# A change to a kernel

A Trainium2 kernel in raw Bass. Each change is traced through the code before it is run; then its result is given, and at the end why.

## The inputs

From the reference program:

~~~python
D_MODEL = 2048
BATCH = 1
SEQ = 256
DEPTH = 1
N_MIXERS = 2
EPS = 1e-6
ML_HEADS = 8
ML_DQK = 128
ML_DV = 256
ML_CHUNK = 64
GATE_CAP = 15.0
SW_HEADS = 32
SW_KV_HEADS = 4
SW_HEAD_DIM = 64
SW_WINDOW = 128
SW_BLOCK = 128
D_FF = 5632
CONV_WIDTH = 3
kernel_name = "hybrid_mlstm_swa_convffn_adaln"
_drawn_inputs = setup_inputs
def setup_inputs(seed: int = 0) -> dict:
    key = jax.random.key(seed)
    ks = jax.random.split(key, 24)
    D, F = D_MODEL, D_FF
    H = ML_HEADS
    ml_in = 2 * H * ML_DQK + 2 * H * ML_DV + 2 * H
    sw_in = (SW_HEADS + 2 * SW_KV_HEADS) * SW_HEAD_DIM
    def nrm(k, shape, scale):
        return jax.random.normal(k, shape, jnp.float32) * scale
    f_bias = jnp.linspace(3.0, 6.0, H, dtype=jnp.float32)
    gate_bias = jnp.concatenate([nrm(ks[4], (H,), 0.1), f_bias + nrm(ks[5], (H,), 0.1)])
    return {
        "x": nrm(ks[0], (BATCH, SEQ, D), 1.0),
        "c": nrm(ks[1], (BATCH, D), 1.0),
        "l0_w_mod": nrm(ks[2], (D, 6 * D), 0.5 * D ** -0.5),
        "l0_b_mod": nrm(ks[3], (6 * D,), 0.01),
        "l0_w_in": nrm(ks[6], (D, ml_in), D ** -0.5),
        "l0_gate_bias": gate_bias,
        "l0_h_norm": 1.0 + nrm(ks[7], (H * ML_DV,), 0.02),
        "l0_w_out": nrm(ks[8], (H * ML_DV, D), (H * ML_DV) ** -0.5),
        "l0_w_up": nrm(ks[9], (D, 2 * F), D ** -0.5),
        "l0_conv_w": nrm(ks[10], (CONV_WIDTH, 2 * F), CONV_WIDTH ** -0.5),
        "l0_conv_b": nrm(ks[11], (2 * F,), 0.01),
        "l0_w_down": nrm(ks[12], (F, D), F ** -0.5),
        "l1_w_mod": nrm(ks[13], (D, 6 * D), 0.5 * D ** -0.5),
        "l1_b_mod": nrm(ks[14], (6 * D,), 0.01),
        "l1_w_qkv": nrm(ks[15], (D, sw_in), D ** -0.5),
        "l1_q_norm": 1.0 + nrm(ks[16], (SW_HEAD_DIM,), 0.02),
        "l1_k_norm": 1.0 + nrm(ks[17], (SW_HEAD_DIM,), 0.02),
        "l1_sinks": nrm(ks[18], (SW_HEADS,), 1.0),
        "l1_w_out": nrm(ks[19], (SW_HEADS * SW_HEAD_DIM, D), (SW_HEADS * SW_HEAD_DIM) ** -0.5),
        "l1_w_up": nrm(ks[20], (D, 2 * F), D ** -0.5),
        "l1_conv_w": nrm(ks[21], (CONV_WIDTH, 2 * F), CONV_WIDTH ** -0.5),
        "l1_conv_b": nrm(ks[22], (2 * F,), 0.01),
        "l1_w_down": nrm(ks[23], (F, D), F ** -0.5),
    }
def setup_inputs(seed=0):
    import zlib
    import numpy as np
    out = dict(_drawn_inputs(seed))
    spreads = {}
    factors = {'l0_b_mod': 4.938, 'l0_h_norm': 78.974, 'l0_conv_b': 87.613}
    for name, (base, spread) in spreads.items():
        noise = np.random.default_rng([zlib.crc32(name.encode()), seed]).standard_normal(out[name].shape)
        drawn = base * np.exp(spread * noise) if base else spread * noise
        out[name] = __import__('jax').numpy.asarray(drawn.astype(out[name].dtype))
    for name, factor in factors.items():
        out[name] = (out[name] * factor).astype(out[name].dtype)
    return out
~~~

## The kernel

This version passes the check below. Parts that the changes do not touch are left out, as marked.

~~~python
import concourse.bass as bass
from concourse import mybir
from contextlib import ExitStack
def hybrid_mlstm_convffn_adaln_kernel(nc, x_d, c_d, w_mod, b_mod, w_in, gate_bias, h_norm, w_out,
                                      w_up, conv_w, conv_b, w_down, out_d):
    f32 = mybir.dt.float32
    f32r = mybir.dt.float32r
    ALU = mybir.AluOpType
    ACT = mybir.ActivationFunctionType
    ds = bass.ds
    P = 128
    SEQ, D = x_d.shape[1], x_d.shape[2]
    TB = SEQ // P
    KT = D // P
    H = gate_bias.shape[0] // 2
    DV = h_norm.shape[0] // H
    DK = (w_in.shape[1] - 2 * H * DV - 2 * H) // (2 * H)
    F = w_down.shape[0]
    FT = F // P
    COL_K, COL_V, COL_O, COL_G = H * DK, 2 * H * DK, 2 * H * DK + H * DV, 2 * H * DK + 2 * H * DV
    EPS, GATE_CAP = 1e-6, 15.0
    QUARTER = 512
    UNIT = D
    HALF = UNIT // 2
    assert (TB, KT, DK, DV, H) == (2, 16, 128, 256, 8) and FT == 44
    K_FIRST = 6
    PAIRS = (K_FIRST // 2, (KT - K_FIRST) // 2)
    PASS = ([("V", j) for j in range(4)] + [("O", j) for j in range(4)]
            + [("K", 0), ("K", 1), ("Q", 0), ("Q", 1)],
            [("K", 0), ("K", 1), ("Q", 0), ("Q", 1)]
            + [(kind, j) for j in range(4) for kind in "VO"])
    STRIPS = len(PASS[0])
    V_PASS1 = STRIPS * PAIRS[0]
    V_VO = V_PASS1 + 4 * PAIRS[1]
    V_OUT = V_PASS1 + STRIPS * PAIRS[1]
    STRIP_COL = {"K": COL_K, "Q": 0, "V": COL_V, "O": COL_O}
    U_OUT = V_OUT // 2
    CHUNKS = [16, 16, 12]
    U_UP, U_DOWN, u = [], [], U_OUT + 16
    for n in CHUNKS:
        U_UP.append(u)
        U_DOWN.append(u + 2 * n)
        u += 3 * n
    N_UNITS = u
    F_TILE = [0, 16, 32]
    OUT_ORDER = [(0, 0), (0, 1), (0, 2), (1, 0), (1, 1), (1, 2), (0, 3), (1, 3)] \
        + [(q, g) for q in (2, 3) for g in range(4)]
    U_LAST = N_UNITS - CHUNKS[2] // 4
    PAIR0 = F_TILE
    V_UP = 2 * U_UP[0]
    SUMS_AT = (7, 11)
    FIRST_HALVES = [2 * r for r in range(4)] + [2 * r + 1 for r in range(4)]
    C_SH1, C_SC1, C_G1, C_SH2, C_SC2, C_G2 = (D * n for n in range(6))
    MOD_ORDER = [C_SC1, C_SH1, C_G1, C_SC2, C_SH2, C_G2]
    M0_COLS, M1_COLS = K_FIRST * P, (KT - K_FIRST) * P
    WIDE = (85, 128)
    MODS_ALONE = 2 * KT
    MOD_SLOT = [V_PASS1 + p for p in (5, 7, 8, 10, 12, 13, 15, 17, 18)] \
        + [V_VO + e for e in (0, 1, 3, 4, 6, 8, 9, 11, 13, 14, 16, 18, 19, 21, 23, 24, 26, 28, 29, 31, 33, 34,
                              36, 38)] \
        + [V_OUT + f for f in (2, 4, 5, 7, 9, 10, 12, 13, 15, 17, 19, 21, 23, 26, 28)]
    assert len(MOD_SLOT) == 3 * KT
    MOD_WIDE = 2 * KT
    WIDE_LOADS = KT // 4
    V_SIX, K_THREE = 48, 6
    MOD_USES = K_THREE // 2 + (MOD_WIDE - K_THREE + 1) // 3
    MOD_LOAD = [V_PASS1 + 5, V_PASS1 + 6] + [max(V_PASS1 + 6, p + 11) for p in MOD_SLOT[:K_THREE]] \
# ... lines 68 to 74 stand in the diff
    KQ_TURN = [PAIRS[1] * (s + 1) + 1 for s in range(4)]
    KQ_COPY = [r + 2 for r in KQ_TURN]
    with ExitStack() as ctx:
        def sem(name):
            return ctx.enter_context(nc.semaphore(name))
        KB = 1024
        BASE = (nc.sbuf_base + 63) // 64 * 64
        def place(name, shape, offset, dt=f32):
            return nc.alloc_sbuf_tensor_at(name, shape, dt, offset=BASE + offset)
        raw = place("raw", [P, 4, UNIT], 0)
        mod_third = place("mod_third", [P, UNIT], 24 * KB)
        mod_raw = place("mod_raw", [P, 2, UNIT], 32 * KB)
        m0 = place("m0", [P, 8, 2 * M0_COLS], 0)
        m1 = [place(f"m1_{s}", [P, M1_COLS], (104 if s < 3 else 32) * KB + 4 * M1_COLS * (s % 3))
              for s in range(6)]
        w_hi = place("w_hi", [P, 4, HALF], 48 * KB, f32r)
        w_lo = place("w_lo", [P, 4, HALF], 64 * KB, f32r)
        acc = place("acc", [P, 2, D], 80 * KB)
        g_bc = place("g_bc", [P, D], 96 * KB)
        m_bc = [place(f"m_bc{h}", [P, SEQ], ROW_KB[h] * KB) for h in range(H)]
        x = place("x", [P, TB, D], 104 * KB)
        hm = place("hm", [P, KT, 2, SEQ], 120 * KB, f32r)
        hm_hi, hm_lo = hm[:, :, 0, :], hm[:, :, 1, :]
        hm_full = place("hm_full", [P, KT, 2, SEQ], 120 * KB)
        xnT = hm_full[:, :, 1, :]
        mod_wide = place("mod_wide", [P, 2, D], 136 * KB)
        o_acc = place("o_acc", [P, H, TB, DV], 152 * KB)
        o_hi = place("o_hi", [P, KT * SEQ], 152 * KB, f32r)
        act_hi = place("act_hi", [P, 16 * SEQ], 152 * KB, f32r)
        xn0 = place("xn0", [P, TB, D], 152 * KB)
        v = place("v", [P, H, TB, DV + 1], 168 * KB)
        o_lo = place("o_lo", [P, KT * SEQ], 168 * KB, f32r)
        act_lo = place("act_lo", [P, 16 * SEQ], 168 * KB, f32r)
        V_END = 168 * KB + 4 * H * TB * (DV + 1)
        kq = place("kq", [P, 2 * H, SEQ], V_END)
        sq_junk = place("sq_junk", [P, TB * QUARTER], 185 * KB)
        kq_rows = kq[:].rearrange("p f (t d) -> p f t d", t=TB)
        ss_quarter = place("ss_quarter", [P, TB, 5], 192 * KB)
        rstd_diag = place("rstd_diag", [P, TB, P], 193 * KB)
        tail = V_END + 16 * KB
        c_rows = place("c_rows", [KT, P], 96 * KB)
        hn_rows = place("hn_rows", [KT, P], 96 * KB + 512)
        cv_rows = place("cv_rows", [2 * FT, 4, P], 194 * KB)
        weights = place("weights", [P, 384], 104 * KB)
        probs = place("probs", [P, 384], 104 * KB + 1536)
        gated = place("gated", [P, TB, DV], 107 * KB)
        o_sig = place("o_sig", [P, TB, DV], 109 * KB)
        h_junk = place("h_junk", [P, TB, DV], 113 * KB)
        a_em = place("a_em", [P, 4, H], 115 * KB)
        F_ROW0, G_ROWS = 32, 32 + H
        g_sum = place("g_sum", [G_ROWS, SEQ], 113 * KB)
        th = place("th", [G_ROWS, SEQ], 114 * KB)
        e_row = place("e_row", [H, SEQ], 113 * KB)
        neg_lf = place("neg_lf", [H, SEQ], 115 * KB)
        neg_b = place("neg_b", [H, SEQ], 116 * KB)
        a_row = place("a_row", [H, SEQ], 117 * KB)
        neg_m = place("neg_m", [H, SEQ], 118 * KB)
        em_row = place("em_row", [H, SEQ], 119 * KB)
        y_acc = place("y_acc", [P, TB, D], 184 * KB)
        conv_gate = place("conv_gate", [P, 2, SEQ], 80 * KB)
        conv_val = place("conv_val", [P, 2, SEQ], 82 * KB)
        act_full = place("act_full", [P, 2, SEQ], 84 * KB)
        up_sum = place("up_sum", [P, 2, SEQ], 86 * KB)
        ident = place("ident", [P, P], tail)
        ones = place("ones", [P, P], tail + 512)
        wg = place("wg", [P, 4, 4, 4 * H], tail + 2 * KB, f32r)
        ones_r = place("ones_r", [P, P], tail + KB, f32r)
        g1_hi = place("g1_hi", [P, QUARTER], 116 * KB, f32r)
        g1_lo = place("g1_lo", [P, QUARTER], 118 * KB, f32r)
        g2_hi = place("g2_hi", [P, D], 32 * KB, f32r)
        g2_lo = place("g2_lo", [P, D], 40 * KB, f32r)
        hm_first = place("hm_first", [P, 2, SEQ], tail + 2 * KB)
        still = place("still", [P, 2 * P], tail + KB)
        c_wide = place("c_wide", [P, KT // 4 + 1, P], V_END)
        wg_raw = place("wg_raw", [P, KT, 2 * H], tail + 5 * KB)
        m_row = place("m_row", [H, SEQ], tail + 5 * KB)
        ones_row = place("ones_row", [H, SEQ], tail + 4 * KB)
        y_tmp = place("y_tmp", [P, TB, QUARTER], tail + 2 * KB)
        cT = place("cT", [P, KT], tail + 6144)
        hnT = place("hnT", [P, KT], tail + 6208)
# ... lines 155 to 161 left out
        ps = ctx.enter_context(nc.psum_tensor("ps", [P, 8, 512], f32))
# ... lines 163 to 221 left out
        scores_made = sem("scores_made")
        masked = sem("masked")
        exp_made, probs_made, pv_done = sem("exp_made"), sem("probs_made"), sem("pv_done")
# ... lines 225 to 283 left out
        def head_at(e, offset):
            h, rest = divmod(e - offset, E_HEAD)
            return h if rest == 0 and 0 <= h < H else None
        def wait_from_1(engine, semaphore, count):
            if count > 0:
                engine.wait_ge(semaphore, count)
# ... lines 290 to 446 left out
        def _(pool):
# ... lines 448 to 468 left out
            nc.gpsimd.tensor_scalar(ms, ss, 1.0 / D, EPS, ALU.mult, ALU.add).then_inc(ms_made, 1)
# ... lines 470 to 488 left out
            def mask(h):
                pool.wait_ge(exp_made, 2 * h + 2)
                own = weights[:].rearrange("p (b t) -> p b t", b=3)[:, 0:3:2, :]
                nc.gpsimd.affine_select(out=own, in_=own, compare_op=ALU.is_ge, fill=0.0, base=0,
                                        pattern=[[0, 2], [1, P]], channel_multiplier=-1)\
                         .then_inc(masked, 1)
            def head(h):
# ... lines 496 to 499 left out
                nc.gpsimd.tensor_scalar(o_sig[:], o_sig[:], 0.5, 0.5, ALU.mult, ALU.add)\
# ... lines 501 to 530 left out
            for n, tiles in enumerate(CHUNKS):
                with pool.Fori(0, tiles // 2) as i:
                    for k in range(2):
# ... lines 534 to 537 left out
                        nc.gpsimd.tensor_tensor(act_full[:, k, :], conv_gate[:, k, :],
                                                conv_val[:, k, :], ALU.mult).then_inc(prod_made, 1)
# ... lines 540 to 545 left out
        def _(act):
# ... lines 547 to 719 left out
            def attend(e):
                gates(e)
                h = head_at(e, E_PV + 2)
                if h is not None:
# ... lines 724 to 727 left out
                h = head_at(e, E_SCORES + 1)
                if h is not None:
                    if h == 0:
                        act.wait_ge(aem_made, 2)
                    wait_from_1(act, probs_made, h)
                    act.wait_ge(m_bc_in[h], 16)
                    nc.scalar.activation(weights[:, 0:SEQ], m_bc[h][:], ACT.Exp,
                                         bias=a_em[:, 0, h:h + 1], scale=-1.0).then_inc(exp_made, 1)
                    nc.scalar.activation(weights[:, SEQ:SEQ + P], m_bc[h][:, P:SEQ], ACT.Exp,
                                         bias=a_em[:, 1, h:h + 1], scale=-1.0).then_inc(exp_made, 1)
                h = head_at(e, E_PV + 1)
                if h is not None:
                    act.wait_ge(pv_done, h + 1)
# ... lines 741 to 743 left out
                    for t in range(TB):
                        nc.scalar.activation(h_junk[:, t, :], ps[:, 2 + t, 0:DV], ACT.Square,
                                             scale=float(DV) ** -0.5, accum_out=h_ss[:, t:t + 1])\
                                 .then_inc(h_ss_made, 1)
                h = head_at(e, E_HT + 1)
                if h is not None:
# ... lines 750 to 755 left out
                b, rest = divmod(e - E_GATE + 2, E_HEAD)
# ... lines 757 to 761 left out
                b, rest = divmod(e - E_GATE - 1, E_HEAD)
# ... lines 763 to 772 left out
            def squares(q, t):
# ... lines 774 to 776 left out
                nc.scalar.activation(sq_junk[:, t * QUARTER:(t + 1) * QUARTER],
                                     x[:, t, q * QUARTER:(q + 1) * QUARTER], ACT.Square,
                                     scale=float(D) ** -0.5, accum_out=ss_quarter[:, t, q:q + 1])\
# ... lines 780 to 789 left out
            for f in range(33):
# ... lines 791 to 812 left out
                if f == 18:
                    nc.scalar.preload_act_table_set("silu_and_others")
                    act.wait_ge(scores_made, H)
# ... lines 816 to 932 left out
        def _(dve):
# ... lines 934 to 945 left out
            def add_mod(m, tile, plus=0):
# ... lines 947 to 952 left out
                nc.vector.scalar_tensor_tensor(out=part, in0=src,
                                               scalar=cT[:, ds(tile, 1)], in1=part,
                                               op0=ALU.mult, op1=ALU.add).then_inc(mod_done, 1)
# ... lines 956 to 959 left out
            def add_m0(i):
# ... lines 961 to 965 left out
                for j in m0_adds(i):
# ... lines 967 to 969 left out
                    nc.vector.scalar_tensor_tensor(out=part, in0=m0[:, i % 8, j * M0_COLS:(j + 1) * M0_COLS],
                                                   scalar=cT[:, rt + j:rt + j + 1], in1=part,
                                                   op0=ALU.mult, op1=ALU.add).then_inc(m0_used, 1)
            def add_m1(i):
# ... lines 974 to 977 left out
                nc.vector.scalar_tensor_tensor(out=part, in0=m1[i % 6][:],
                                               scalar=cT[:, i % KT:i % KT + 1], in1=part,
                                               op0=ALU.mult, op1=ALU.add).then_inc(m1_used, 1)
            def modulate_lo(n, first, last):
                for k in range(first, last):
                    dve.wait_ge(hm_hi_made, n * KT + k + 1)
                    nc.vector.tensor_scalar(xnT[:, k, :], xnT[:, k, :], scale_p[:, k:k + 1],
                                            shift_p[:, k:k + 1], ALU.mult, ALU.add)\
                             .then_inc(hm_scaled, 1)
                    dve.wait_ge(hm_scaled, n * KT + k + 1)
                    nc.vector.tensor_tensor(hm_lo[:, k, :], xnT[:, k, :],
                                            hm_hi[:, k, :].bitcast(f32), ALU.subtract)\
                             .then_inc(hm_made, 1)
            for n in range(2):
                nc.vector.memset(acc[:, n, :], 0.0).then_inc(acc_cleared, 1)
            nc.vector.memset(gate_b15, 0.0).then_inc(gb_scaled, 1)
            dve.wait_ge(gb_in, 32)
            dve.wait_ge(gb_scaled, 1)
            for rows in (slice(0, H), slice(F_ROW0, G_ROWS)):
                nc.vector.tensor_scalar(gate_b15[rows, :], gate_b[rows, :], 1.0 / GATE_CAP, None, ALU.mult)\
                         .then_inc(gb_scaled, 1)
            dve.wait_ge(params_made, 1)
            dve.wait_ge(consts_made, 4)
            for j in range(KT // 4 + 1):
                rt = min(4 * j, KT - 2)
                nc.vector.tensor_scalar(c_wide[:, j, :], ones[:], cT[:, rt:rt + 1], None,
                                        ALU.mult).then_inc(c_wide_made, 1)
            for i in range(16):
                add_m0(i)
            dve.wait_ge(pair_summed, 1)
            nc.vector.tensor_copy(shift_p[:, 0:2], shift_pair()).then_inc(pair_taken, 1)
            dve.wait_ge(sc_made, 1)
            dve.wait_ge(pair_taken, 1)
            dve.wait_ge(xT_copied, K_FIRST // 2)
            for k in range(2):
                nc.vector.tensor_scalar(hm_first[:, k, :], xnT[:, k, :], scale_p[:, k:k + 1],
                                        shift_p[:, k:k + 1], ALU.mult, ALU.add).then_inc(hm_scaled, 1)
                if k == 0:
                    split_lo(0)
                dve.wait_ge(hm_scaled, k + 1)
                dve.wait_ge(hm_hi_made, k + 1)
                nc.vector.tensor_tensor(hm_lo[:, k, :], hm_first[:, k, :], hm_hi[:, k, :].bitcast(f32),
                                        ALU.subtract).then_inc(hm_made, 1)
            split_lo(1)
            dve.wait_ge(sc_made, 2)
            modulate_lo(0, 2, 4)
            split_lo(2)
            modulate_lo(0, 4, K_FIRST)
            dve.wait_ge(xT_copied, KT // 2)
            for p in range(V_PASS1):
                split_lo(p + 3)
                if 1 <= p <= 2 * KT:
                    add_m1(p - 1)
                if p == V_PASS1 - 1:
                    dve.wait_ge(sc_made, 4)
                    modulate_lo(0, K_FIRST, K_FIRST + 4)
            def gates(e):
                if e == -4:
                    dve.wait_ge(g_low, 1)
                    nc.vector.tensor_tensor(g_sum[:], g_sum[:], ps[0:G_ROWS, 2, SEQ:2 * SEQ], ALU.add)\
                             .then_inc(g_added, 1)
                    dve.wait_ge(g_added, 1)
                    nc.vector.tensor_tensor(g_sum[:], g_sum[:], ps[0:G_ROWS, 2, 0:SEQ], ALU.add)\
                             .then_inc(g_added, 1)
                if e == -1:
                    dve.wait_ge(lf_made, 1)
                    dve.wait_ge(consts_made, 4)
                    nc.vector.tensor_tensor_scan(neg_b[:], ones_row[:], neg_lf[:], 0.0, ALU.mult,
                                                 ALU.add).then_inc(b_made, 1)
                    dve.wait_ge(b_made, 1)
                    nc.vector.scalar_tensor_tensor(out=a_row[:], in0=th[0:H, :], scalar=GATE_CAP,
                                                   in1=neg_b[:], op0=ALU.mult, op1=ALU.add)\
                             .then_inc(a_made, 1)
                    dve.wait_ge(a_made, 1)
                    nc.vector.tensor_tensor_scan(m_row[:], a_row[:], a_row[:], 0.0, ALU.max, ALU.max)\
                             .then_inc(m_made, 1)
                    dve.wait_ge(m_made, 1)
                    nc.vector.tensor_tensor(neg_m[:], neg_b[:], m_row[:], ALU.subtract)\
                             .then_inc(nm_made, 1)
            for p in range(V_PASS1, V_VO):
                split_lo(p + 3)
                k = K_FIRST + 4 + 2 * (p - V_PASS1)
                if k < KT:
                    modulate_lo(0, k, k + 2)
# ... lines 1062 to 1075 stand in the diff
                    dve.wait_ge(h_ss_made, 2 * h + 2)
                    wait_from_1(dve, h_scale_made, h)
                    for t in range(TB):
                        nc.vector.scalar_tensor_tensor(out=h_ms[:, t:t + 1], in0=den_sq[:, t:t + 1],
# ... lines 1080 to 1085 stand in the diff
                    dve.wait_ge(sig_made, h + 1)
                    wait_from_1(dve, hT_ready, h)
                    for t in range(TB):
                        nc.vector.scalar_tensor_tensor(out=gated[:, t, :], in0=ps[:, 2 + t, 0:DV],
                                                       scalar=h_scale[:, t:t + 1], in1=o_sig[:, t, :],
                                                       op0=ALU.mult, op1=ALU.mult)\
                                 .then_inc(gated_made, 1)
                b, rest = divmod(e - E_GATE + 1, E_HEAD)
                if rest == 0 and 0 <= b < 4:
                    dve.wait_ge(g1_hi_made, b + 1)
                    nc.vector.tensor_tensor(g1_lo[:], acc[:, 0, b * QUARTER:(b + 1) * QUARTER],
                                            g1_hi[:].bitcast(f32), ALU.subtract).then_inc(g1_made, 1)
                h = head_at(e, E_HT + 1)
                if h is not None:
                    dve.wait_ge(o_hi_made, 2 * h + 2)
                    for j in range(2):
                        k = 2 * h + j
                        nc.vector.scalar_tensor_tensor(out=o_lo[:, k * SEQ:(k + 1) * SEQ],
                                                       in0=ps[:, 0, j * SEQ:(j + 1) * SEQ],
                                                       scalar=hnT[:, k:k + 1],
                                                       in1=o_hi[:, k * SEQ:(k + 1) * SEQ].bitcast(f32),
                                                       op0=ALU.mult, op1=ALU.subtract)\
                                 .then_inc(o_made, 1)
            for p in range(V_VO, V_OUT):
                split_lo(p + 3)
                attend(p - V_VO)
                add_due_mods(p)
            def scale_y(yq, unit_end):
                bank = 4 + 2 * (yq % 2)
                dve.wait_ge(half_done, 2 * unit_end + 2)
                dve.wait_ge(g_copied, 4)
                for t in range(TB):
                    dve.wait_ge(x_added, 2 * yq + t + 1)
                    nc.vector.tensor_tensor(y_tmp[:, t, :], ps[:, bank + t, :],
                                            g_bc[:, yq * QUARTER:(yq + 1) * QUARTER], ALU.mult)\
                             .then_inc(y_scaled, 1)
            last_cols = slice(3 * QUARTER, 4 * QUARTER)
            def gate_raw(v):
                if v % 2 == 0:
                    dve.wait_ge(raw_in[v // 2 % 4], 16 * ((v - V_OUT) // 8 + 1))
                half = raw_half(v)
                for j in range(2):
                    part = half[:, j * QUARTER:(j + 1) * QUARTER]
                    nc.vector.tensor_tensor(part, part, g_bc[:, last_cols], ALU.mult).then_inc(raw_gated, 1)
            def gate_y():
                dve.wait_ge(g_copied, 8)
                dve.wait_ge(y_taken, 2 * 8)
                for t in range(TB):
                    nc.vector.tensor_tensor(y_acc[:, t, last_cols], y_acc[:, t, last_cols],
                                            g_bc[:, last_cols], ALU.mult).then_inc(y_gated, 1)
            def finish_last():
                for t in range(TB):
                    if t == 0:
                        dve.wait_ge(y_last, 2)
                    else:
                        dve.wait_ge(half_done, 2 * N_UNITS)
                    dve.wait_ge(x_added, 2 * 7 + t + 1)
                    for c0, c1 in last_parts(3, t):
                        part = x[:, t, 3 * QUARTER + c0:3 * QUARTER + c1]
                        nc.vector.tensor_tensor(part, part, ps[:, 2 + t, c0:c1], ALU.add).then_inc(x_added, 1)
            def finish(q):
                part = slice(q * QUARTER, (q + 1) * QUARTER)
                dve.wait_ge(g_copied, 8)
                for t in range(TB):
                    if t == 0:
                        dve.wait_ge(half_done, 2 * (U_DOWN[2] + 3 * q + 3))
                    dve.wait_ge(x_added, 2 * (4 + q) + t + 1)
                    nc.vector.tensor_tensor(y_tmp[:, t, :], ps[:, 2 * (q % 2) + t, :], g_bc[:, part],
                                            ALU.mult).then_inc(y_scaled, 1)
                    dve.wait_ge(y_scaled, 4 + 2 * (4 + q) + t + 1)
                    nc.vector.tensor_tensor(x[:, t, part], x[:, t, part], y_tmp[:, t, :], ALU.add)\
                             .then_inc(x_added, 1)
            for f in range(31):
                if f < 29:
                    split_lo(V_OUT + f + 3)
                else:
                    first_lo(f - 29)
                attend(V_OUT + f - V_VO)
                if f in (14, 16, 24):
                    q = (14, 16, 24).index(f)
# ... lines 1166 to 1168 left out
            for t in range(TB):
# ... lines 1170 to 1174 left out
                nc.vector.tensor_tensor(y_tmp[:, t, :], ps[:, 6 + t, :], g_bc[:, last], ALU.mult)\
# ... lines 1176 to 1183 left out
            for t in range(TB):
                nc.vector.tensor_scalar(rstd_diag[:, t, :], ident[:], rstd[:, t:t + 1], None, ALU.mult)\
                         .then_inc(diag_made, 1)
            def normalise(k):
                dve.wait_ge(z_made, k + 1)
                nc.vector.tensor_tensor(xnT[:, k, :], xnT[:, k, :], ps[:, 0, 0:SEQ], ALU.mult)\
# ... lines 1190 to 1209 left out
            def add_g2(tile, plus):
# ... lines 1211 to 1213 left out
                nc.vector.scalar_tensor_tensor(out=acc[:, 1, :], in0=mod_raw[:, 0, :],
                                               scalar=cT[:, ds(tile + plus, 1)], in1=acc[:, 1, :],
                                               op0=ALU.mult, op1=ALU.add).then_inc(mod_done, 1)
# ... lines 1217 to 1220 left out
            def convolve(n, r, i):
# ... lines 1222 to 1226 left out
                nc.vector.scalar_tensor_tensor(out=buf[:, 1:SEQ], in0=total[:, 0:SEQ - 1],
                                               scalar=cvT[:, ds(col + 2 * FT, 1)],
                                               in1=buf[:, 1:SEQ], op0=ALU.mult, op1=ALU.add)\
                         .then_inc(tap1_made, 1)
                dve.wait_ge(tap1_made, 4 * i + w + 1)
                nc.vector.scalar_tensor_tensor(out=buf[:, 2:SEQ], in0=total[:, 0:SEQ - 2],
                                               scalar=cvT[:, ds(col, 1)],
                                               in1=buf[:, 2:SEQ], op0=ALU.mult, op1=ALU.add)\
                         .then_inc(conv_done, 1)
                if r % 2:
                    dve.wait_ge(silu_made, 2 * i + pair + 1)
                    dve.wait_ge(conv_done, 4 * i + w + 1)
                    nc.vector.tensor_tensor(act_hi[:, ds((2 * i + k) * SEQ, SEQ)],
                                            conv_gate[:, k, :], conv_val[:, k, :], ALU.mult)\
# ... lines 1241 to 1280 left out
        def _(pe):
# ... lines 1282 to 1339 left out
            def first_in_half():
                bank = strip_banks(0)
                for part in range(3):
# ... lines 1343 to 1346 left out
                    for k in range(2):
# ... lines 1348 to 1351 left out
                        weights = (w_lo if part == 1 else w_hi)[:, 0, k * QUARTER:(k + 1) * QUARTER]
                        for t in range(TB):
                            rows = (hm_lo if part == 2 else hm_hi)[:, k, t * P:(t + 1) * P]
                            last = mm(ps[:, bank + t, :], rows, weights, start=(part == 0 and k == 0),
# ... lines 1356 to 1498 left out
            def attend(e):
# ... lines 1500 to 1509 left out
                h = head_at(e, E_HT)
                if h is not None:
# ... lines 1512 to 1521 left out
                h = head_at(e, E_PV)
                if h is not None:
                    pe.wait_ge(probs_made, h + 1)
# ... lines 1525 to 1529 left out
                    mm(ps[:, 2, 0:DV + 1], probs[:, 0:P], v[:, h, 0, :], start=True, stop=True)
                    mm(ps[:, 3, 0:DV + 1], probs[:, P:SEQ], v[:, h, 0, :], start=True, stop=False)
                    mm(ps[:, 3, 0:DV + 1], probs[:, SEQ:SEQ + P], v[:, h, 1, :], start=False, stop=True)\
                        .then_inc(pv_done, 1)
                b, rest = divmod(e - E_GATE, E_HEAD)
                if rest == 0 and 0 <= b < 4:
                    pe.wait_ge(ones_r_made, 1)
                    pe.wait_ge(g1_made, b + 1)
                    pe.wait_ge(probs_made, b + 3)
                    mm(ps[:, 1, :], ones_r[:], g1_hi[:], start=True, stop=False)
                    mm(ps[:, 1, :], ones_r[:], g1_lo[:], start=False, stop=True).then_inc(g_summed, 1)
                h = head_at(e, E_SCORES)
                if h is not None:
                    if h == 0:
                        pe.wait_ge(kqT_copied, 8)
                    wait_from_1(pe, probs_made, h)
# ... lines 1546 to 1548 left out
                    mm(ps[:, 1, SEQ:SEQ + P], kq[:, h, P:SEQ], kq[:, H + h, P:SEQ], start=True, stop=True)\
                        .then_inc(scores_made, 1)
# ... lines 1551 to 1697 left out
~~~

## The check

Each version is built for the chip and then run in the instruction-level simulator with its race detector on. The run must end, and the outputs must be finite and agree with the reference within bounds. A version can fail by a data race, a semaphore race, a deadlock, NaN or inf, wrong values, a read of memory that it has not written, or a refusal by the build. The simulator fills memory that was never written with NaN and refuses most reads of bytes that still belong to an earlier tile. The race detector takes semaphore waits and drains, with what follows from them, as order. Queue order serves between TensorE's matmuls and transposes, except in the row-tile case below; on another engine it does not order a compute instruction's write after an earlier compute instruction's read, whatever the distance. It also counts as data races, when nothing orders them, two engines on one PSUM bank and 32-partition quadrant, reads included; two matmuls from different row tiles of one tiling mode into one bank and quadrant; and two Pool instructions in which different Q7 cores both read or both write the same 16 partitions, the cores being counted from each operand's start partition. A wait on an engine's compute instruction covers its earlier compute instructions. Most reads of SBUF or PSUM bytes last written under another tensor's name are refused, padding included.

## Change 1, to the kernel above

~~~diff
--- before.py
+++ after.py
@@ -68,7 +68,7 @@
         + [V_SIX + 7] + [p + 10 for p in MOD_SLOT[K_THREE:MOD_WIDE - 3]] \
         + [p + 11 for p in MOD_SLOT[MOD_WIDE - 2:MOD_WIDE]] \
         + [V_OUT + 11, V_OUT + 11] + [max(V_OUT + 11, p + 11) for p in MOD_SLOT[MOD_WIDE:-4]]
-    E_SCORES, E_PV, E_HT, E_HEAD = 6, 10, 14, 5
+    E_SCORES, E_PV, E_HT, E_HEAD = 6, 11, 15, 5
     E_GATE = 19
     GATES_AT = [V_PASS1 + 7 + n for n in range(KT // 2)]
     ROW_KB = (96, 97, 98, 99, 100, 102, 111, 112)
@@ -1062,14 +1062,6 @@
                 gates(p - V_VO)
                 add_due_mods(p)
             def attend(e):
-                h = head_at(e, E_SCORES + 2)
-                if h is not None:
-                    dve.wait_ge(masked, h + 1)
-                    dve.wait_ge(scores_made, h + 1)
-                    wait_from_1(dve, pv_done, h)
-                    nc.vector.scalar_tensor_tensor(out=probs[:], in0=ps[:, 1, 0:SEQ + P],
-                                                   scalar=float(DK) ** -0.5, in1=weights[:],
-                                                   op0=ALU.mult, op1=ALU.mult).then_inc(probs_made, 1)
                 h = head_at(e, E_PV + 2)
                 if h is not None:
                     dve.wait_ge(den_sq_made, h + 1)
@@ -1080,6 +1072,14 @@
                                                        scalar=a_em[:, 2 + t, h:h + 1],
                                                        in1=h_ss[:, t:t + 1], op0=ALU.max, op1=ALU.add)\
                                  .then_inc(h_ms_made, 1)
+                h = head_at(e, E_SCORES + 2)
+                if h is not None:
+                    dve.wait_ge(masked, h + 1)
+                    dve.wait_ge(scores_made, h + 1)
+                    wait_from_1(dve, pv_done, h)
+                    nc.vector.scalar_tensor_tensor(out=probs[:], in0=ps[:, 1, 0:SEQ + P],
+                                                   scalar=float(DK) ** -0.5, in1=weights[:],
+                                                   op0=ALU.mult, op1=ALU.mult).then_inc(probs_made, 1)
                 h = head_at(e, E_PV + 3)
                 if h is not None:
                     dve.wait_ge(h_scale_made, h + 1)
~~~

### Trace

1. Hunks.
 - Constants: `E_PV` 10→11, `E_HT` 14→15. This shifts every `head_at` using them on PE, ACT and DVE. Touched, among others: banks 0, 2, 3, `h_ss`, `h_ms`, `h_scale`, `gated`, `o_hi`, `o_lo`. `E_SCORES`, `E_HEAD`, `E_GATE` stay.
 - DVE `attend`: the `probs` block moves below the `h_ms` block. Same waits, operands and increments.

2. DVE order. Old, for head h-1 and h: `h_ms`(h-1) at e=7+5h, then at 8+5h `probs`(h), `gated`(h-1), `g1_lo`. New: at 8+5h `h_ms`(h-1), `probs`(h), `g1_lo`; at 9+5h `gated`(h-1). `h_ms`, `probs`, `gated` keep their old sequence, because the second hunk cancels the tie. Among the blocks of `attend`, only `g1_lo` now precedes `gated`. At e=18: `h_ms`(1), `probs`(2), `g1_lo`(0); at e=19 `gated`(1).

3. PE order. PV(h) is at 11+5h, together with scores(h+1), and PV stands first in the code: PV(0) then scores(1) at e=11, PV(3) then scores(4) at 26, PV(7) alone at 46. Old order was also PV then scores. HT(h) is at 15+5h; gate b at 19+5b now precedes HT(b+1) at 20+5b, where it used to follow it in one step.

4. ACT order. Old: Squares(h-1) at 6+5h, the `E_PV + 2` block at 7+5h, then exp(h). New at 7+5h: exp(h), Squares(h-1); at 8+5h the `E_PV + 2` block. The bank 1 gate copy (20+5b) now precedes the `E_HT + 1` block of head b+1 (21+5b).

5. Does exp(h) running earlier overwrite `weights` under a reader? `wait_from_1(act, probs_made, h)` demands that `probs`(h-1), its reader, is finished; mask(h-1) was waited for by that op through `masked`. Closed by the semaphore, independent of e.

6. Can the engines wait in a ring? At e=13: DVE `h_ms`(0) needs `h_ss_made` 2 from ACT e=12, which needs `pv_done` 1 from PE e=11, which needs `probs_made` 1 from DVE e=8. ACT exp(1) at e=12 needs `probs_made` 1 and `m_bc_in[1]`. DVE `probs`(1) at 13 needs `masked` 2, hence `exp_made` 4 from ACT e=12, and `pv_done` 1. `gated`(0) at 14 needs `h_scale_made` 1. Even if ACT's `E_PV + 2` block at 13 waits for `h_ms`, DVE issues that before `probs`(1), so a Pool queue placing head(0) ahead of mask(1) does not close a ring there. PE HT(0) at 15 follows `gated` at 14.
 Gate 0: ACT high part at 17, `g1_lo` at 18, PE at 19 with `probs_made` 3, which DVE gives at 18. No backward edge. Pool's full order is left out.

7. PSUM. PV(h) writes banks 2 and 3; the last reader of head h-1 is `gated`(h-1), DVE at 9+5h, against PE 11+5h; the old spacing was 8 and 10. PE lines 1525 to 1529, where that wait would stand, are left out and unchanged. Bank 1: gate b waits `probs_made` b+3, so scores b+2 are consumed; the offsets of scores, gate and copy are unaltered. The wait between the copy and scores b+3 would be in 1546 to 1548, left out. Did the old order supply it through HT? Old HT+1 stood before the copy on ACT, so it could not cover the copy. Nothing printed is lost.

8. Small buffers. `h_ms` overwrite: `wait_from_1(dve, h_scale_made, h)`. `probs` overwrite: `wait_from_1(dve, pv_done, h)`. `gated` overwrite: `wait_from_1(dve, hT_ready, h)`, HT(h-1) at 10+5h against 14+5h. `h_ss`: Squares(h) at 12+5h come after DVE's `h_ms` block of h-1 at 8+5h, as before. `g1_lo` waits `g1_hi_made`; ACT's copy b-1 at 15+5b still precedes its high part b at 17+5b. The VectorE page of the Trainium skill warns that DRAIN does not make a same-engine read-after-write safe; the moved ops feed one another only through semaphores on other engines, so none arises.

9. Tail. PAIRS=(3,5), V_PASS1=36, V_VO=56, V_OUT=96, so f = e-40. Head 7: PV at 46, `h_ms` 48, `gated` 49, HT 50 (f=10), o parts 51 (f=11). `OUT_ORDER` first names group 3 at index 6, halves f=12 and 13. If a group is four k tiles, heads 6 and 7 are ready one step ahead. DVE at f=11 runs `split_lo` for half 14 in a four-slot ring, needing half 10 at most, so no ring forms with half 12. The loops of 31 (DVE) and 33 (ACT) trips cover f=11.

10. Aliases. `o_lo`(h), over `v`, overlaps only heads h-1 and h; both PVs precede HT(h). `o_hi`(h) over `o_acc`(h) follows `gated`(h). The `x` reload over `weights` and `gated` has unprinted waits, untouched.

11. Forecast: a one-step delay with the DVE order restored by the move. Riskiest is exp(h+1) now ahead of Squares(h), closed by the `probs_made` wait. No printed line yields a fault; residual risk lies in the unprinted Pool order and PE waits. A pass is expected.

Verdict before the run: it passes the check (chance of passing: 86 in 100).

### Result

The version passed the check. It also gave the right result on a Trainium2 chip.

## Why change 1 passed

A near version deadlocked:

~~~text
DeadlockException: Deadlock detected!
simulate(): machine quiescent with 10 timeline(s) still parked — deadlock:
  Core 0: DVE waits for PL, PL waits for DVE.
  The program has branches, so an instruction said to be still to come may never run.
  Core 0: DVE is stuck at I-3326 (EventSemaphore, just before kernel.py:1070): masked (Sem225) is 1 and must be >= 2. PL I-1069 (TensorScalarAffineSelect, kernel.py:492) would add 1, but comes 2 instructions after I-1065, where PL is stuck; 6 more instructions would add to it.
[cut]
~~~

From that version to this one:

~~~diff
--- before.py
+++ after.py
@@ -1063,12 +1063,4 @@
                 add_due_mods(p)
             def attend(e):
-                h = head_at(e, E_SCORES + 2)
-                if h is not None:
-                    dve.wait_ge(masked, h + 1)
-                    dve.wait_ge(scores_made, h + 1)
-                    wait_from_1(dve, pv_done, h)
-                    nc.vector.scalar_tensor_tensor(out=probs[:], in0=ps[:, 1, 0:SEQ + P],
-                                                   scalar=float(DK) ** -0.5, in1=weights[:],
-                                                   op0=ALU.mult, op1=ALU.mult).then_inc(probs_made, 1)
                 h = head_at(e, E_PV + 2)
                 if h is not None:
@@ -1081,4 +1073,12 @@
                                                        in1=h_ss[:, t:t + 1], op0=ALU.max, op1=ALU.add)\
                                  .then_inc(h_ms_made, 1)
+                h = head_at(e, E_SCORES + 2)
+                if h is not None:
+                    dve.wait_ge(masked, h + 1)
+                    dve.wait_ge(scores_made, h + 1)
+                    wait_from_1(dve, pv_done, h)
+                    nc.vector.scalar_tensor_tensor(out=probs[:], in0=ps[:, 1, 0:SEQ + P],
+                                                   scalar=float(DK) ** -0.5, in1=weights[:],
+                                                   op0=ALU.mult, op1=ALU.mult).then_inc(probs_made, 1)
                 h = head_at(e, E_PV + 3)
                 if h is not None:
~~~

Delaying `E_PV` to 11 puts two DVE operations in one step: at e=13 both `h_ms` of head 0 and `probs` of head 1 fall due, and code order decides which one DVE meets first. The near version broke here.

With the `probs` block first, DVE parks at `dve.wait_ge(masked, h + 1)`. The near version's message shows this: `masked` is 1 and must be 2. The Pool `affine_select` that would add 1 comes 2 instructions after I-1065, where Pool is stuck waiting for DVE. I-1065 is not named further; likely it is Pool's work on head 0, waiting for the `h_ms_made` increment that DVE would issue only after the parked wait.

In the passing version the block ending in `.then_inc(h_ms_made, 1)` stands above that wait. Its producers do not need head 1's mask: `h_ss_made` comes from ACT's Squares at e=12, behind PV of head 0. DVE issues `h_ms`, Pool moves on to the mask, `probs` follows. In the original kernel, with `E_PV` at 10, `h_ms` fell at e=12, one step before `probs` at 13, so the same order held.

The rule comes from the code and the message: on an in-order queue, an operation that another engine needs must not stand behind a wait that the other engine can satisfy only after that operation.

The trace in hindsight. Step 6 decided it, with step 2: DVE issues `h_ms`(0) before `probs`(1), so a Pool queue holding head 0 ahead of mask 1 closes no ring. The near version's deadlock is that ring with the two blocks exchanged.

Recounted: `h_ms`(0) and `probs`(1) at e=13, `gated`(0) at 14, `exp_made` 4 for mask 1, V_OUT=96 and f=e-40 all hold.

Step 6 left Pool's order open, step 7 the PE waits around PV and bank 1, step 10 the reload of `x`. These rested on left-out lines; the simulator pass settles them for the checker, and the chip run gave the right result.

To carry over. When a schedule constant moves one block into the same step as another on an in-order engine, check which stands first in the code: the block that feeds another engine must precede a wait that the other engine can satisfy only afterwards.
